# A change to a kernel

A Trainium2 kernel in Tile. Each change is traced through the code before it is run; then its result is given, and at the end why.

## The inputs

From the reference program:

~~~python
D_MODEL = 2048
BATCH = 1
SEQ = 256
DEPTH = 1
N_MEM = 256
EPS = 1e-5
D_MIX = D_MODEL
D_A = D_MIX // 2
D_B = D_MIX - D_A
CHUNK = 128
A_GROUPS = 8
A_GROUP_DIM = D_A // A_GROUPS
HEAD_DIM = 64
B_Q_HEADS = D_B // HEAD_DIM
B_KV_HEADS = 2
B_GROUP = B_Q_HEADS // B_KV_HEADS
WINDOW = 128
BLOCK = 128
X_HEADS = 4
X_HEAD_DIM = D_MODEL // X_HEADS
D_FF = 5632
IN_COLS = 2 * D_A + D_B + 2 * B_KV_HEADS * HEAD_DIM
NEG = -1e30
kernel_name = "hybrid_sgu_swa_sink_macaron_layer"
_drawn_inputs = setup_inputs
def setup_inputs(seed: int = 0) -> dict:
    key = jax.random.key(seed)
    ks = jax.random.split(key, 32)
    L, D, F = DEPTH, D_MODEL, D_FF
    def nrm(k, shape, scale):
        return jax.random.normal(k, shape, dtype=jnp.float32) * scale
    def gain(k, shape):
        return 1.0 + 0.05 * jax.random.normal(k, shape, dtype=jnp.float32)
    return {
        "x": nrm(ks[0], (BATCH, SEQ, D), 1.0),
        "mem": nrm(ks[1], (BATCH, N_MEM, D), 1.0),
        "g_ffn1": gain(ks[2], (L, D)),
        "w1_gate": nrm(ks[3], (L, D, F), D ** -0.5),
        "w1_up": nrm(ks[4], (L, D, F), D ** -0.5),
        "w1_down": nrm(ks[5], (L, F, D), F ** -0.5),
        "g_mix": gain(ks[6], (L, D)),
        "w_in": nrm(ks[7], (L, D, IN_COLS), D ** -0.5),
        "g_v": gain(ks[8], (L, D_A)),
        "w_s": nrm(ks[9], (L, A_GROUPS, CHUNK, CHUNK), 0.5 * CHUNK ** -0.5),
        "b_s": 1.0 + 0.1 * jax.random.normal(ks[10], (L, A_GROUPS, CHUNK), dtype=jnp.float32),
        "sinks": nrm(ks[11], (L, B_Q_HEADS), 0.5),
        "g_a_out": gain(ks[12], (L, D_A)),
        "g_b_out": gain(ks[13], (L, D_B)),
        "w_out": nrm(ks[14], (L, D_MIX, D), D_MIX ** -0.5),
        "g_x": gain(ks[15], (L, D)),
        "g_mem": gain(ks[16], (L, D)),
        "w_xq": nrm(ks[17], (L, D, D), D ** -0.5),
        "w_xkv": nrm(ks[18], (L, D, 2 * D), D ** -0.5),
        "w_xo": nrm(ks[19], (L, D, D), D ** -0.5),
        "g_ffn2": gain(ks[20], (L, D)),
        "w2_gate": nrm(ks[21], (L, D, F), D ** -0.5),
        "w2_up": nrm(ks[22], (L, D, F), D ** -0.5),
        "w2_down": nrm(ks[23], (L, F, D), F ** -0.5),
        "g_final": gain(ks[24], (D,)),
    }
def setup_inputs(seed=0):
    import zlib
    import numpy as np
    out = dict(_drawn_inputs(seed))
    spreads = {}
    factors = {'g_v': 7.448, 'sinks': 4.316, 'g_x': 8.0, 'g_mem': 8.0, 'g_ffn2': 3.952}
    for name, (base, spread) in spreads.items():
        noise = np.random.default_rng([zlib.crc32(name.encode()), seed]).standard_normal(out[name].shape)
        drawn = base * np.exp(spread * noise) if base else spread * noise
        out[name] = __import__('jax').numpy.asarray(drawn.astype(out[name].dtype))
    for name, factor in factors.items():
        out[name] = (out[name] * factor).astype(out[name].dtype)
    return out
~~~

## The kernel

This version passes the check below. Parts that the changes do not touch are left out, as marked.

~~~python
from contextlib import ExitStack
import concourse.bass as bass
import concourse.tile as tile
from concourse import mybir
from concourse.masks import make_identity
from concourse._compat import with_exitstack
F32 = mybir.dt.float32
F32R = mybir.dt.float32r
AF = mybir.ActivationFunctionType
ALU = mybir.AluOpType
AX = mybir.AxisListType
P = 128
T = 256
TB = 2
D = 2048
DA = 1024
EPS = 1e-5
WARM = 11
NEG = -1e30
NG = D // 512
PINNED = {mybir.EngineType.PE}
G_FFN1, G_MIX, G_X, G_MEM, G_FFN2, G_Y, B_S = 0, 16, 32, 48, 64, 80, 96
N_SMALL = 104
# ... lines 24 to 46 left out
):
    nc = tc.nc
    ctx.enter_context(tc.manual_schedule(engines=PINNED))
    const = ctx.enter_context(tc.tile_pool(name="const", bufs=1))
    stream = ctx.enter_context(tc.tile_pool(name="stream", bufs=2))
    fp = ctx.enter_context(tc.tile_pool(name="fp", bufs=14))
    mid = ctx.enter_context(tc.tile_pool(name="mid", bufs=12))
    tmp = ctx.enter_context(tc.tile_pool(name="tmp", bufs=6))
    tiny = ctx.enter_context(tc.tile_pool(name="tiny", bufs=4))
    acc = ctx.enter_context(tc.tile_pool(name="acc", bufs=4, space=bass.MemoryType.PSUM))
    trp = ctx.enter_context(tc.tile_pool(name="trp", bufs=4, space=bass.MemoryType.PSUM))
    uid = [0]
    def nm(s):
        uid[0] += 1
        return f"{s}_{uid[0]}"
    def m4(s):
        return mid.tile([P, 1024], F32, tag="m4", name=nm(s))
    def s2(s):
        return tmp.tile([P, 512], F32, tag="s2", name=nm(s))
    def bank(s):
        return trp.tile([P, 512], F32, tag="tr", name=nm(s))
    sm = const.tile([P, N_SMALL], F32, name="sm")
    nc.scalar.dma_start(sm, small)
    ones = const.tile([P, P], F32, name="ones")
    nc.vector.memset(ones, 1.0)
    def silu_table():
        t = tiny.tile([P, 1], F32, tag="warmed", name=nm("warmed"))
        return nc.scalar.activation(t, ones[:, :1], AF.Silu)
# ... lines 75 to 78 left out
    ident = const.tile([P, P], F32, name="ident")
    make_identity(nc, ident)
    snk = const.tile([P, 16], F32, name="snk")
    nc.gpsimd.dma_start(snk, sinks.to_broadcast([P, 16]))
    mhalf = const.tile([P, 2], F32, name="mhalf")
    nc.gpsimd.memset(mhalf, -0.5)
    band = const.tile([P, 256], F32, name="band")
# ... lines 86 to 94 left out
    h = const.tile([P, TB, D], F32, name="h")
    def rstd_of(parts, n, width, nt=TB):
        ss = tiny.tile([P, nt], F32, tag="ss", name=nm("ss"))
        if n > 1:
            nc.vector.tensor_reduce(out=ss, in_=parts, axis=AX.X, op=ALU.add)
        else:
            ss = parts.rearrange("p t n -> p (t n)")
        ms = tiny.tile([P, nt], F32, tag="ms", name=nm("ms"))
        nc.vector.tensor_scalar(ms, ss, 1.0 / width, EPS, op0=ALU.mult, op1=ALU.add)
        rs = tiny.tile([P, nt], F32, tag="rs", name=nm("rs"), bufs=8)
        nc.gpsimd.tensor_tensor(rs, ms, mhalf[:, :nt], ALU.pow)
        return rs
    def square_into(parts_ap, src, width):
        junk = s2("junk")
        nc.scalar.activation(junk[:, :width], src, AF.Square, accum_out=parts_ap)
    def split_scaled(hi, lo, src, g):
        nc.scalar.activation(hi, src, AF.Copy, scale=g)
        nc.vector.scalar_tensor_tensor(
            out=lo, in0=src, scalar=g, in1=hi.bitcast(F32), op0=ALU.mult, op1=ALU.subtract
        )
    def split(hi, lo, src):
        nc.scalar.copy(hi, src)
        nc.vector.tensor_tensor(lo, src, hi.bitcast(F32), ALU.subtract)
    def products(o, passes):
        for i, (a, b) in enumerate(passes):
            nc.tensor.matmul(o, a, b, start=i == 0, stop=i == len(passes) - 1)
    BASE = {
# ... lines 122 to 126 left out
    SUMS = {"N": (), "C": ("S3", "S5"), "S": ("S3", "S1", "S2", "S4"), "D": ("S3", "S1", "S2", "S4")}
    shared = []
    def form(s):
        return [fp.tile([P, 4, P], F32R, tag=t, name=nm(s + t)) for t in ("fh", "fl")]
    class Pair:
        def __init__(self, s, kind, base=None):
            self.kind = kind
            self.base = base or form(s)
            if kind in "SD":
                self.sums = form(s)
                if kind == "D":
                    self.more = [
                        const.tile([P, 2, P], F32R, tag="more" + t, name=nm(s + "more")) for t in "hl"
# ... lines 140 to 146 left out
        def __getitem__(self, key):
            name, kind = key
            names, part = BASE[self.kind], self.base
            if name not in names:
                names, part = SUMS[self.kind], self.sums
                if kind == "C" and self.kind == "D":
                    names, part = SUMS["C"], self.more
            i = names.index(name)
            return part[0][:, i, :], part[1][:, i, :]
# ... lines 156 to 160 left out
        elif p.kind in "SD":
# ... lines 162 to 174 left out
    def laid(kind, k, tb):
        return BASE[kind].index(f"A{tb + 1}{k + 1}")
    def transposed(s, kind, src):
        ps = bank(s).rearrange("p (k t) -> p k t", k=4)
        for k in range(2):
            for tb in range(TB):
                nc.tensor.transpose(ps[:, laid(kind, k, tb), :], src(tb, k), ident)
        return ps
    def row_tile(kind, v, k):
        return v[:, k::2, :] if kind == "C" else v[:, 2 * k:2 * k + 2, :]
    def pair_from_rows(s, kind, src, gcol):
        ps = transposed(s, kind, src)
        p = Pair(s, kind)
# ... lines 188 to 199 left out
    def rows_of(srcT, i):
        return srcT[i * T:(i + 1) * T, :].rearrange("(k p) t -> p k t", p=P)
    def row_loaded(p, raw, i, k, gcol):
        c = gcol + 2 * i + k
        hi, lo = [row_tile("N", t, k) for t in p.base]
        split_scaled(hi, lo, raw[:, k, :].rearrange("p (b t) -> p b t", b=2), sm[:, c:c + 1])
    def load_blocks(s, kind, srcT, i):
        raw = s2(s + "r").rearrange("p (k t) -> p k t", k=4)
        src = rows_of(srcT, i)
        for tb in range(TB):
            a, b = laid(kind, 0, tb), laid(kind, 1, tb)
            nc.gpsimd.dma_start(raw[:, a:b + 1:b - a, :], src[:, :, tb * P:(tb + 1) * P])
        return raw
    def pair_normalized(s, kind, raw, i, gcol, by_token):
        turned = 1 if kind == "S" else 0
        for k in range(2):
            c = gcol + 2 * i + k
            o = row_tile(kind, raw, k)
            nc.vector.scalar_tensor_tensor(
                out=o, in0=o, scalar=sm[:, c:c + 1], in1=by_token[:, turned:turned + 2, :],
                op0=ALU.mult, op1=ALU.mult,
            )
        p = Pair(s, kind)
        fill(s, p, raw)
        return p
    SLOT = {"B12": 0, "B11": 1, "B22": 2, "B21": 3}
    PRODUCTS = {
# ... lines 227 to 248 left out
    def load(s, w, kind, pieces, between):
        raw = stream.tile([P, 4, 512], F32, tag="raw", name=nm(s + "w"), bufs=3)
        wh = stream.tile([P, 4, 512], F32R, tag="wh", name=nm(s + "wh"))
        wl = stream.tile([P, 4, 512], F32R, tag="wl", name=nm(s + "wl"))
        b = {name: (wh[:, i, :], wl[:, i, :]) for name, i in SLOT.items()}
        if kind == "S":
            nc.sync.dma_start(raw, w)
            t = stream.tile([P, 4, 512], F32, tag="t", name=nm(s + "t"), bufs=1)
# ... lines 257 to 262 left out
            for i, names in enumerate((("T1", "T3"), ("T2", "T4"))):
                th, tl = [
                    stream.tile([P, 2, 512], F32R, tag=f"{n}{i}", name=nm(s + n), bufs=1)
                    for n in ("th", "tl")
                ]
                split(th, tl, t[:, 2 * i:2 * i + 2, :])
                for j, name in enumerate(names):
                    b[name] = th[:, j, :], tl[:, j, :]
        elif pieces:
            for n, i in enumerate(pieces):
                between(n)
                nc.sync.dma_start(raw[:, i, :], w[:, i, :])
                split(wh[:, i, :], wl[:, i, :], raw[:, i, :])
# ... lines 276 to 280 left out
    class Unit:
        def __init__(self, s, kinds, late=("P1", "Q6", "Q7", "R"), alone=(), sparse=False, clear=False):
            self.s = s
            self.late = late if "S" in kinds else ()
            self.kinds = kinds
            self.left = {}
            for kind in kinds:
                for name, *terms in PRODUCTS[kind]:
                    self.left[name] = self.left.get(name, 0) + 3 * len(terms)
            self.alone = alone
            self.sparse = sparse
            self.clear = clear
            self.gate_first = False
            self.begun = set()
            self.kept = []
            self.banks = {}
        def __getitem__(self, name):
            return self.banks[name]
        def multiply(self, kind, p, b, by_bank):
            steps, behind = self.passes(kind, p, b, by_bank)
            self.run(steps + behind)
            chunks_done[self.s] = chunks_done.get(self.s, 0) + 1
        def multiply_two(self, first, second, between):
            steps = [self.passes("N", p, b, True)[0] for p, b in (first, second)]
            half = len(steps[0]) // 2
            for tb in range(TB):
                for k in range(tb * half, (tb + 1) * half, half // 2):
                    for s in steps:
                        self.run(s[k:k + half // 2])
                between(tb)
        def passes(self, kind, p, b, by_bank):
            steps, behind = [], []
            order = PRODUCTS[kind]
            if self.gate_first and by_bank:
                p2, q3, r, q4 = order
                if self.begun:
                    order = p2, q3, q4, r
                else:
                    order = [(x[0], x[k]) for k in (1, 2) for x in (p2, q4, q3, r)]
            for name, *terms in order:
                if name not in self.banks:
                    pool, tag = (trp, "tr") if name in self.late else (acc, "acc")
                    self.banks[name] = pool.tile([P, 512], F32, tag=tag, name=nm(self.s + name))
                for an, bn in terms:
                    (ah, al), (bh, bl) = p[an, kind], b[bn]
                    steps += [(name, ah, bh), (name, al, bh)]
                    last = steps if by_bank or (kind == "S" and bn[0] == "B") else behind
                    last.append((name, ah, bl))
            return steps, behind
        def run(self, steps):
            for n, (name, x, y) in enumerate(steps):
                self.left[name] -= 1
                nc.tensor.matmul(
                    self.banks[name], x, y, start=name not in self.begun, stop=self.left[name] == 0
                )
                self.begun.add(name)
                if n % 6 == 5:
                    side_step()
    side = []
    now = [0]
    held = [False]
    ends = [None]
    def side_add(gen):
        side.append([now[0], gen])
    def side_run(item):
        try:
            item[0] = now[0] + next(item[1])
        except StopIteration:
            side.remove(item)
    tight = [False]
    piece = [0]
    def side_step():
        now[0] += 1
        if ends[0] is not None and now[0] > ends[0]:
            return
        if not held[0] and not (tight[0] and now[0] < piece[0] + 3):
            for item in side:
                if item[0] <= now[0]:
                    piece[0] = now[0]
                    side_run(item)
                    return
    def until(done):
        while not done():
            side_run(side[0])
    def have(pairs, i):
        until(lambda: pairs[i] is not None)
        return pairs[i]
    pending = []
    later = []
    def flush():
        while pending:
            run, post = pending.pop(0)
            run()
            if post is not None:
                with tc.high_priority():
                    post()
    def turn(run, post):
        flush()
        pending.append((run, post))
        for n, f in [x for x in later if x[0] == 0]:
            f()
        later[:] = [(n - 1, f) for n, f in later if n]
    def push(u, i, w, p, post=None, pieces=None, beside=None, before=None, ending=None):
        if before is not None and i:
            before(i)
        b = load(u.s, w, u.kinds[i], pieces, lambda n: before(i, n) if i == 0 else None)
        if beside is not None:
            beside(i)
        def run():
            first, last = [f("S") if "S" in u.kinds else -1 for f in (u.kinds.find, u.kinds.rfind)]
            if u.late and all(name in u.left for name in u.late):
                held[0] = first <= i <= last
                ends[0] = now[0] + 2 if u.clear and i == first - 1 else None
            held[0] = held[0] or i in u.alone
            tight[0] = u.sparse and first <= i <= last
            if ending is None:
                u.multiply(u.kinds[i], p(), b, i in (0, len(u.kinds) - 1))
            elif not u.kept:
                u.kept.append((p(), b))
            else:
                u.multiply_two(u.kept[0], (p(), b), ending)
            held[0] = False
            ends[0] = None
        turn(run, post)
    BLOCKS = (("P2", 0, 0), ("Q3", 0, 1), ("R", 1, 1), ("Q4", 1, 0))
    def unit(s, w, cb, pairs, late, beside=None, alone=()):
        u = Unit(s, "N" * 8, alone=alone)
        for i in range(8):
            push(
                u, i, w[i, cb], lambda i=i: have(pairs, i),
                (lambda: late({(tb, j): u[name] for name, tb, j in BLOCKS})) if i == 7 else None,
                beside=beside,
            )
    def narrow_unit(s, w, pairs, late, beside):
        ps = []
        for c in range(2):
            raw = stream.tile([P, 8, 256], F32, tag="raw", name=nm(s + "w"), bufs=3)
            wh = stream.tile([P, 8, 256], F32R, tag="wh", name=nm(s + "wh"))
            wl = stream.tile([P, 8, 256], F32R, tag="wl", name=nm(s + "wl"))
# ... lines 420 to 422 left out
            def run(c=c, wh=wh, wl=wl):
                if c == 0:
                    ps.extend(acc.tile([P, 512], F32, tag="acc", name=nm(s)) for _ in range(TB))
                for k in range(8):
                    p = have(pairs, (c * 8 + k) // 2)
                    side_step()
                    for tb in range(TB):
                        hi, lo = p[f"A{tb + 1}{k % 2 + 1}", "N"]
                        for i, (x, y) in enumerate(((hi, wh), (lo, wh), (hi, wl))):
                            nc.tensor.matmul(
                                ps[tb][:, :256], x, y[:, k, :],
                                start=c + k + i == 0, stop=c == 1 and k == 7 and i == 2,
                            )
            turn(run, (lambda: late(ps)) if c == 1 else None)
    KINDS = "DCSCSCSC"
    FEWER, MORE = "CCSCSCSC", "SCSCSCSC"
    ORDER = ((0, 1, 2, 3, 4, 5, 6, 7), (0, 1, 3, 2, 4, 5, 6, 7))
    KINDS_M = "CCSCSCSC"
    KINDS_MIX = "CCCSCCSC"
    KINDS_X = "CCCSCCSC"
    KINDS_O = "NNNSNSNN"
    HALVES_O = ("NNNNNSNN", "NNNSNSNN")
    LATE_O = ("P1", "Q5", "Q6", "Q7")
    KINDS_D = "NNSNSNSN" + "NSNSNSN" + "NNSNSNN"
    def seven_early(u, got):
        for name in ("p1", "v", "z"):
            got[name] = s2(u.s + name)
        nc.scalar.copy(got["p1"], u["P1"])
        nc.vector.tensor_tensor(got["v"], u["Q6"], got["p1"], ALU.subtract)
        nc.vector.tensor_tensor(got["z"], u["Q7"], got["v"], ALU.add)
    def seven_late(u, got, dst):
        p1, v, z = got["p1"], got["v"], got["z"]
        nc.vector.tensor_tensor(dst(0, 0), u["P2"], p1, ALU.add)
        nc.vector.tensor_tensor(dst(1, 1), u["Q5"], z, ALU.add)
        nc.vector.tensor_tensor(v, u["Q5"], v, ALU.add)
        nc.vector.tensor_tensor(dst(0, 1), u["Q3"], v, ALU.add)
        nc.vector.tensor_tensor(dst(1, 0), u["Q4"], z, ALU.subtract)
    def seven_unit(s, kinds, w, cb, pairs, dst, late=None, beside=None, alone=()):
        u = Unit(s, kinds, alone=alone, sparse=True)
        got = {}
        def end():
            if dst is None:
                at = {(0, 0): got["p1"], (1, 1): s2(s), (0, 1): got["v"], (1, 0): got["z"]}
                seven_late(u, got, lambda tb, j: at[tb, j])
                late(at)
                return
            seven_late(u, got, dst)
            if late is not None:
                late()
        for i in range(8):
            push(
                u, i, w[i, cb], lambda i=i: have(pairs, i),
                lambda i=i: (i == kinds.rindex("S") and seven_early(u, got), i == 7 and end()),
                beside=beside,
            )
    def adds(s, c, j0, on_block=None):
        def hb(tb, j):
            return h[:, tb, (j0 + j) * 512:(j0 + j + 1) * 512]
        def add(into, src, tb, j, op=ALU.add):
            nc.vector.scalar_tensor_tensor(
                out=into, in0=src, scalar=c, in1=hb(tb, j), op0=ALU.mult, op1=op
            )
        def early(u):
            p1, v, z = s2(s + "p1"), s2(s + "v"), s2(s + "z")
            nc.scalar.activation(p1, u["P1"], AF.Copy, scale=c)
            nc.vector.scalar_tensor_tensor(
                out=v, in0=u["Q6"], scalar=c, in1=p1, op0=ALU.mult, op1=ALU.subtract
            )
            nc.vector.scalar_tensor_tensor(
                out=z, in0=u["Q7"], scalar=c, in1=v, op0=ALU.mult, op1=ALU.add
            )
            for j, tb in ((1, 0), (1, 1)):
                add(hb(tb, j), u["Q5"], tb, j)
            def rest():
                nc.vector.tensor_tensor(hb(0, 0), hb(0, 0), p1, ALU.add)
                nc.vector.tensor_tensor(hb(0, 1), hb(0, 1), v, ALU.add)
                nc.vector.tensor_tensor(hb(1, 1), hb(1, 1), z, ALU.add)
                nc.vector.tensor_tensor(hb(1, 0), hb(1, 0), z, ALU.subtract)
            if on_block is None:
                later.append((2, rest))
            else:
                later.append((0, rest))
        def late(u, blocks=range(TB)):
            for name, tb, j in BLOCKS:
                if tb in blocks:
                    add(hb(tb, j), u[name], tb, j)
                    if on_block is not None:
                        on_block(j0 + j, tb)
        return early, late
    def added_unit(s, w, cb, pairs, on_block):
        kinds = HALVES_O[cb]
        u = Unit(s, kinds, LATE_O, clear=True)
        early, end = adds(s, 1.0, 2 * cb, on_block)
        last = len(kinds) - 1
        for i in range(len(kinds)):
            push(
                u, i, w[i, cb],
                lambda i=i: (have(pairs, 7 if i == kinds.index("S") else i), pairs[i])[1],
                lambda i=i: early(u) if i == kinds.rindex("S") else end(u) if i == last else None,
            )
    def ffn(s, get, rs, wgu, wd, on_block, first=None, on_token_block=None):
        acts = [None] * 22
        pairs = [None] * 22
        def rows_done(c, rows_):
            a = m4(s + "a").rearrange("p (q k t) -> p q k t", q=2, k=4)
            def work():
                for q in range(2):
                    yield 6 if q == 0 else 1
                    ps = transposed(
                        s + "a", KINDS_D[2 * c + q],
                        lambda tb, k: rows_[tb][:, (2 * q + k) * P:(2 * q + k + 1) * P],
                    )
                    nc.scalar.copy(a[:, q], ps)
                    acts[2 * c + q] = a[:, q]
            side_add(work())
        def gated(up, sg, r, tb):
            nc.scalar.activation(
                sg[1], sg[0], AF.Silu, scale=1.0 if r is None else r[:, tb:tb + 1]
            )
            if r is None:
                nc.vector.tensor_tensor(sg[1], up, sg[1], ALU.mult)
            else:
                nc.vector.scalar_tensor_tensor(
                    out=sg[1], in0=up, scalar=r[:, tb:tb + 1], in1=sg[1], op0=ALU.mult, op1=ALU.mult
                )
        def inner(i):
            if pairs[i] is None:
                raw = have(acts, i)
                pairs[i] = Pair(s + "a", KINDS_D[i])
                fill(s + "a", pairs[i], raw)
        def gu_unit(c):
            got = {}
            def late(u):
                r = rs()
                c22 = s2(s + "u")
                at = {(0, 0): got["p1"], (1, 1): c22, (0, 1): got["v"], (1, 0): got["z"]}
                seven_late(u, got, lambda tb, j: at[tb, j])
                gated(at[0, 1], (at[0, 0], at[0, 0]), r, 0)
                gated(c22, (at[1, 0], at[1, 0]), r, 1)
                rows_done(c, (at[0, 0], at[1, 0]))
# ... lines 563 to 567 left out
            for i in range(8):
                push(
# ... lines 570 to 573 left out
                    beside=lambda i: (
                        first[2](8 + i) if first is not None and c == 1
                        else rs() if (c, i) == (0, 5) else inner(i - 5) if c == 10 and i >= 5 else None
                    ),
                )
        def plain_gu_unit(c):
            pairs_, before, prep, rs0 = first
            u = Unit(s + "g", "N" * 8, alone=(7,))
            u.gate_first = True
            def late():
                r = rs0()
                sg = [s2(s + "sg") for _ in range(TB)]
                for tb, (g, up) in enumerate((("P2", "Q3"), ("Q4", "R"))):
                    gated(u[up], (u[g], sg[tb]), r, tb)
                rows_done(c, sg)
            pieces = {0: (1, 0, 3, 2), 1: (1, 3, 0, 2)}
            for i in range(8):
                push(
                    u, i, wgu[i, c], lambda i=i: have(pairs_, i), late if i == 7 else None,
                    pieces=pieces.get(i), beside=prep, before=before,
                )
        for c in range(11):
            if first is not None and c == 0:
                plain_gu_unit(c)
            else:
# ... lines 599 to 601 left out
        seq = [i for t in turns for i in t]
        at = 0
        for n, idx in enumerate(turns):
            half = n % 2
            kinds = "".join(KINDS_D[i] for i in idx)
            u = Unit(s + "d", kinds)
            early, late = adds(s + "d", 0.5, 2 * half, on_block if n > 1 else None)
            for q, i in enumerate(idx):
                at += 1
                def ahead(q, at=at, kinds=kinds):
                    inner(seq[min(at, len(seq) - 1)])
                    todo = [j for j in seq[at + 1:at + 7] if pairs[j] is None]
                    if kinds[q] == "N" and todo:
                        inner(todo[0])
                ending = None
                if on_token_block is not None and n == 3 and q >= len(kinds) - 2:
                    def ending(tb, u=u, late=late):
                        with tc.high_priority():
                            late(u, (tb,))
                            on_token_block(tb)
                push(
                    u, q, wd[i, half], lambda i=i: (inner(i), pairs[i])[1],
                    lambda q=q, u=u, early=early, late=late, kinds=kinds, ending=ending:
                        (q == kinds.rindex("S") and early(u),
                         q == len(kinds) - 1 and ending is None and late(u)),
                    beside=ahead, ending=ending,
                )
    def next_norm(s, gcol, kinds="NNNNNNNN"):
        mixed = "S" in kinds
        parts = tiny.tile([P, TB, NG], F32, tag="parts", name=nm("parts"))
        pairs = [None] * 8
        done = [0] * NG
        st = {}
        def on_block(j, tb):
            square_into(parts[:, tb, j:j + 1], h[:, tb, j * 512:(j + 1) * 512], 512)
            done[j] += 1
            if not mixed:
                if done[j] == TB:
                    make(j, lambda tb, c: h[:, tb, c:c + P])
            elif j < 2:
                if done[0] + done[1] == 2 * TB:
                    st["est"] = rstd_of(parts[:, :, :2], 2, 1024)
                    def first():
                        yield 2
                        for i in range(2):
                            scaled(i)
                    side_add(first())
            elif done[j] == TB:
                scaled(j)
        def scaled(j):
            r = m4(s + "s").rearrange("p (b c) -> p b c", b=TB)
            for tb in range(TB):
                nc.scalar.activation(
                    r[:, tb], h[:, tb, j * 512:(j + 1) * 512], AF.Copy, scale=st["est"][:, tb:tb + 1]
                )
            make(j, lambda tb, c: r[:, tb, c - j * 512:c - j * 512 + P])
        def make(j, src):
            def work():
                for i in (2 * j, 2 * j + 1):
                    yield 4 if i % 2 == 0 and mixed else 1
                    pairs[i] = pair_from_rows(
                        s, kinds[i], lambda tb, k: src(tb, (2 * i + k) * P), gcol + 2 * i
                    )
            side_add(work())
        def rs():
            if "rs" not in st:
                st["rs"] = rstd_left(parts, st["est"]) if mixed else rstd_of(parts, NG, D)
            return st["rs"]
        return pairs, on_block, rs
    def rstd_left(parts, est):
        ss = tiny.tile([P, TB], F32, tag="ss", name=nm("ss"))
        nc.vector.tensor_reduce(out=ss, in_=parts, axis=AX.X, op=ALU.add)
        ms = tiny.tile([P, TB], F32, tag="ms", name=nm("ms"))
        nc.vector.tensor_scalar(ms, ss, 1.0 / D, EPS, op0=ALU.mult, op1=ALU.add)
        nc.vector.tensor_tensor(ms, ms, est, ALU.mult)
        nc.vector.tensor_tensor(ms, ms, est, ALU.mult)
        rs = tiny.tile([P, TB], F32, tag="rs", name=nm("rs"), bufs=8)
        nc.gpsimd.tensor_tensor(rs, ms, mhalf, ALU.pow)
        return rs
    n0 = []
    n1 = [None] * 8
    parts1 = tiny.tile([P, TB, NG], F32, tag="parts", name=nm("parts"))
# ... lines 684 to 686 left out
    def first_pairs(i, piece=None):
        if i % 2 == 0 and not piece:
            quad[:] = [
                mid.tile([P, 2, 4, P], F32R, tag="m4", name=nm("n0" + t)) for t in ("h", "l")
# ... lines 691 to 701 left out
    def prep1(i):
# ... lines 703 to 712 left out
        for j in {6:(0,),8:(1,),10:(2,),12:(3,)}.get(i, ()):
            normalized(j)
    def blocks_of_x(j0):
        for j in (j0, j0 + 1):
            cols = slice(j * 512, (j + 1) * 512)
            nc.sync.dma_start(h[:, :, cols], x[:, cols].rearrange("(b p) d -> p b d", p=P))
    def normalized(j):
        r = m4("n1s").rearrange("p (b c) -> p b c", b=TB)
        for tb in range(TB):
# ... lines 722 to 724 left out
        def work():
            for q in range(2):
                yield 3 if q == 0 else 1
                n1[2 * j + q] = pair_from_rows(
                    "n1", KINDS[2 * j + q],
                    lambda tb, k: r[:, tb, (2 * q + k) * P:(2 * q + k + 1) * P],
                    G_FFN1 + 4 * j + 2 * q,
                )
# ... lines 733 to 741 left out
    partsm = tiny.tile([P, TB, NG], F32, tag="parts", name=nm("parts"))
    loaded = []
    def beside_queries(i):
        if i == 3:
            rs2_()
        if loaded:
            for tb, mr in enumerate(loaded):
                square_into(partsm[:, tb, i // 2 - 1:i // 2], mr, 512)
            loaded.clear()
        if i % 2 and i < 8:
            j = i // 2
            for tb in range(TB):
                loaded.append(s2("mr"))
                nc.gpsimd.dma_start(loaded[tb], mem[tb * P:(tb + 1) * P, j * 512:(j + 1) * 512])
    qs = [m4("qs") for _ in range(TB)]
    qT = [None] * 2
    def late_q(pq):
        rs2 = rs2_()
        for name, tb, j in BLOCKS:
            nc.scalar.activation(
                qs[tb][:, j * 512:(j + 1) * 512], pq[tb, j], AF.Copy, scale=rs2[:, tb:tb + 1]
            )
        side_add(queries())
# ... lines 765 to 780 left out
    by_token = const.tile([P, 3, P], F32, name="by_token")
    def spread():
        rsm = rstd_of(partsm, NG, D)
        yield 2
        dg = s2("dg")[:, :T].rearrange("p (b t) -> p b t", b=TB)
        for tb in range(TB):
            nc.vector.tensor_scalar_mul(dg[:, tb, :], ident, rsm[:, tb:tb + 1])
        yield 4
        ps = bank("by_token")[:, :T]
        for tb in range(TB):
            nc.tensor.matmul(ps[:, tb * P:(tb + 1) * P], ones, dg[:, tb, :], start=True, stop=True)
        nc.scalar.copy(by_token[:, :2, :].rearrange("p b t -> p (b t)"), ps)
        nc.scalar.copy(by_token[:, 2, :], ps[:, :P])
# ... lines 794 to 796 left out
    def beside_kv(c):
        if c == 0:
            beside_queries(8)
        else:
            side_add(spread())
    def late_kv(pkv):
        rs2 = rs2_()
        for tb in range(TB):
# ... lines 805 to 816 left out
    def keys():
        yield 3
        pk = bank("kTp")
        for g in range(2):
            for tb in range(TB):
                nc.tensor.transpose(
                    pk[:, (g * TB + tb) * P:(g * TB + tb + 1) * P],
                    kd[tb][:, g, :, :].rearrange("p a d -> p (a d)"), ident,
                )
        nc.vector.tensor_copy(kT.rearrange("p g t -> p (g t)"), pk)
    yb = [m4("yb") for _ in range(TB)]
    partsb = tiny.tile([P, TB, 2], F32, tag="partsb", name="partsb")
    attended = []
    def attend(lane):
        yield 6 + 3 * lane
        until(lambda: qT[1] is not None)
        for n in range(TB):
# ... lines 834 to 838 left out
            den = tiny.tile([P, 8], F32, tag="den", name=nm("den"))
            esk = tiny.tile([P, 8], F32, tag="esk", name=nm("esk"))
            for q0 in [b + par for par in range(2) for b in range(0, 8, 2 * per)]:
# ... lines 842 to 859 left out
                mx = tiny.tile([P, 4], F32, tag="mx", name=nm("mx"))
# ... lines 861 to 864 left out
                nmx = tiny.tile([P, 4], F32, tag="nmx", name=nm("nmx"))
# ... lines 866 to 910 left out
    partsv = tiny.tile([P, TB, 2], F32, tag="partsv", name="partsv")
    rsv = []
    def late_v(pv_):
        rs2 = rs2_()
        for name, tb, j in BLOCKS:
            nc.scalar.activation(
                v[tb][:, j * 512:(j + 1) * 512], pv_[tb, j], AF.Gelu, scale=rs2[:, tb:tb + 1]
            )
        for name, tb, j in BLOCKS:
            later.append((1, lambda tb=tb, j=j: square_into(
                partsv[:, tb, j:j + 1], v[tb][:, j * 512:(j + 1) * 512], 512
            )))
        later.append((1, lambda: rsv.append(rstd_of(partsv, 2, DA))))
    seven_unit("v", KINDS_MIX, w_in, 1, n2, None, late_v, alone=(7,))
    def beside_u(i):
        if i == 4:
            for tb in range(TB):
                nc.vector.scalar_tensor_tensor(
                    out=v[tb], in0=v[tb], scalar=rsv[0][:, tb:tb + 1], in1=gv, op0=ALU.mult, op1=ALU.mult
                )
        beside_mT(i)
    def beside_mT(i):
        if loaded:
            mT[i - 2] = pair_normalized("mT", KINDS_M[i - 2], loaded.pop(), i - 2, G_MEM, by_token)
        if 1 <= i <= 8:
            loaded.append(load_blocks("mT", KINDS_M[i - 1], memT, i - 1))
    ya = [m4("u") for _ in range(TB)]
    partsa = tiny.tile([P, TB, 2], F32, tag="partsa", name="partsa")
    ny = [None] * 8
    def late_u(pu):
        rs2 = rs2_()
        for name, tb, j in BLOCKS:
            nc.scalar.activation(
                ya[tb][:, j * 512:(j + 1) * 512], pu[tb, j], AF.Gelu, scale=rs2[:, tb:tb + 1]
            )
        side_add(gate())
    unit("u", w_in, 0, n2, late_u, beside_u, alone=(0,7))
    YFORMS = (9, 10, 11, 16, 16, 17, 17, 18)
    def y_pairs(s, rows_, parts, gcol, k0):
        rs = rstd_of(parts, 2, DA)
        yield 2
        for tb in range(TB):
# ... lines 953 to 963 left out
        for name, tb, j in BLOCKS:
# ... lines 965 to 987 left out
    def late_mv0(ps):
        for name, tb, j in BLOCKS:
            nc.scalar.copy(mv[j][:, tb * 512:(tb + 1) * 512], ps[tb, j])
    unit("mv0", w_xkv, 2, mT, late_mv0, lambda i: beside_mT(8 + i) if i < 2 else None)
    seven_unit("mv1", KINDS_M, w_xkv, 3, mT, lambda tb, j: mv[2 + j][:, tb * 512:(tb + 1) * 512])
    def m4r(s):
        return mid.tile([P, 1024], F32R, tag="m4", name=nm(s))
    def split4(s, src):
        hi, lo = m4r(s), m4r(s)
        split(hi, lo, src)
        return hi, lo
    mk = [None] * 4
    def memory_keys(hd, rows_):
        flat = m4("mkT")
        dst = flat.rearrange("p (k t) -> p k t", k=4)
        for half in range(2):
            yield 1 if half else 4
            pv = bank("mkTp").rearrange("p (k t) -> p k t", k=2)
            for i in range(2):
                for tb in range(TB):
                    c = (2 * half + i) * P
                    nc.tensor.transpose(pv[:, i, tb * P:(tb + 1) * P], rows_[tb][:, c:c + P], ident)
            nc.vector.tensor_copy(dst[:, 2 * half:2 * half + 2, :], pv)
        mk[hd] = flat
    def key_rows(cb):
        kr = [[s2("mk") for _ in range(TB)] for _ in range(2)]
        def late(ps=None):
            if ps is not None:
                for name, tb, j in BLOCKS:
                    nc.scalar.copy(kr[j][tb], ps[tb, j])
            for j in range(2):
                side_add(memory_keys(2 * cb + j, kr[j]))
        return kr, late
    for cb in range(2):
# ... lines 1022 to 1025 left out
    for cb in range(2):
        added_unit("wo", w_out, cb, ny, on3)
    XS = float(512 ** -0.5)
    xo = [None] * 8
    def attend_memory(hd, rows_):
        qh, ql = [m4r("xqT").rearrange("p (k t) -> p k t", k=4) for _ in range(2)]
        for half in range(2):
# ... lines 1033 to 1044 left out
        for tb in range(TB):
# ... lines 1046 to 1048 left out
        mx = tiny.tile([P, TB], F32, tag="xmx", name=nm("xmx"))
# ... lines 1050 to 1052 left out
        den = tiny.tile([P, TB], F32, tag="xden", name=nm("xden"))
        for tb in range(TB):
# ... lines 1055 to 1059 left out
        for tb in range(TB):
# ... lines 1061 to 1069 left out
        ph, pl = [
            tmp.tile([P, 512], F32R, tag="s2", name=nm("xpTs")).rearrange("p (b t) -> p b t", b=2)
# ... lines 1072 to 1075 left out
        for half in range(2):
# ... lines 1077 to 1096 left out
            yield 1
    def late_xq(cb, at):
        rs = rs3_()
        for j in range(2):
            for tb in range(TB):
                nc.scalar.activation(at[tb, j], at[tb, j], AF.Copy, scale=rs[:, tb:tb + 1])
            side_add(attend_memory(2 * cb + j, [at[tb, j] for tb in range(TB)]))
    for cb in range(2):
        seven_unit(
            "xq", KINDS_X, w_xq, cb, n3, None, lambda at, cb=cb: late_xq(cb, at),
            lambda i: rs3_() if i == 3 else None,
        )
    shared.clear()
    n4, on4, rs4_ = next_norm("n4", G_FFN2, KINDS)
    for cb in range(2):
        added_unit("xo", w_xo, cb, xo, on4)
    tc.keep_in_program_order(silu_table())
    gf = []
    for j in range(2):
        g = m4("gf")
        nc.gpsimd.dma_start(g, rows[1:2, j * 1024:(j + 1) * 1024].to_broadcast([P, 1024]))
        gf.append(g)
    partsf = [tiny.tile([P, NG], F32, tag="partsf", name=nm("partsf")) for _ in range(TB)]
    hg = [[m4("hg") for _ in range(2)] for _ in range(TB)]
    known = [tiny.tile([P, 1], F32, tag="known", name=nm("known")) for _ in range(TB)]
    summed = [[] for _ in range(TB)]
    def on_final(j, tb):
        part = partsf[tb][:, j:j + 1]
        square_into(part, h[:, tb, j * 512:(j + 1) * 512], 512)
        summed[tb].append(part)
        if len(summed[tb]) == 2:
            nc.vector.tensor_tensor(known[tb], *summed[tb], ALU.add)
        elif len(summed[tb]) == 3:
            nc.vector.tensor_tensor(known[tb], known[tb], part, ALU.add)
            nc.vector.tensor_scalar(known[tb], known[tb], 1.0 / D, EPS, op0=ALU.mult, op1=ALU.add)
        if j < 2:
            scaled_by_gain(tb, j)
    def scaled_by_gain(tb, j):
        half = slice((j % 2) * 512, (j % 2 + 1) * 512)
        nc.vector.tensor_tensor(
            hg[tb][j // 2][:, half], h[:, tb, j * 512:(j + 1) * 512], gf[j // 2][:, half], ALU.mult
        )
    def finished(tb):
        ms = tiny.tile([P, 1], F32, tag="ms", name=nm("ms"))
        nc.vector.tensor_scalar(
            ms, summed[tb][-1], 1.0 / D, known[tb], op0=ALU.mult, op1=ALU.add
        )
        rs = tiny.tile([P, 1], F32, tag="rs", name=nm("rs"), bufs=8)
        nc.gpsimd.tensor_tensor(rs, ms, mhalf[:, :1], ALU.pow)
        for j in range(2, NG):
            scaled_by_gain(tb, j)
        rows_ = slice(tb * P, (tb + 1) * P)
        first, last = hg[tb]
        at = 512 * tb
        nc.scalar.activation(last[:, at:], last[:, at:], AF.Copy, scale=rs)
        nc.scalar.dma_start(out[rows_, 1024 + at:], last[:, at:])
        nc.vector.tensor_scalar_mul(first, first, rs)
        nc.sync.dma_start(out[rows_, :1024], first)
        if at:
            nc.vector.tensor_scalar_mul(last[:, :at], last[:, :at], rs)
            nc.sync.dma_start(out[rows_, 1024:1024 + at], last[:, :at])
    ffn("f2", lambda i: have(n4, i), rs4_, w2_gu, w2_down, on_final, on_token_block=finished)
    flush()
def kernel(**inputs):
# ... lines 1161 to 1163 left out
    a = {k: np.asarray(v) for k, v in inputs.items()}
    def cols(g):
        return g.reshape(-1, P).T
    x = a["x"].reshape(T, D)
    mem = a["mem"].reshape(T, D)
    g_y = np.concatenate([a["g_a_out"][0], a["g_b_out"][0]])
    small = np.concatenate(
        [cols(a["g_ffn1"][0]), cols(a["g_mix"][0]), cols(a["g_x"][0]), cols(a["g_mem"][0]),
         cols(a["g_ffn2"][0]), cols(g_y), a["b_s"][0].T], axis=1,
    )
    rows = np.zeros((2, D), a["g_final"].dtype)
# ... lines 1175 to 1186 left out
    def chunks(w, ncol):
        kt = 2048 // ncol
        r, c = w.shape
        return w.reshape(r // (kt * P), kt, P, c // ncol, ncol).transpose(0, 3, 2, 1, 4)
    def quads(w1, w2):
        r, c = w1.shape
        v = np.stack([w1, w2]).reshape(2, r // T, 2, P, c // 512, 512)
        v = v.transpose(1, 4, 3, 2, 0, 5)[:, :, :, :, ::-1]
        return v.reshape(r // T, c // 512, P, 4, 512)
    def halves(w):
        r, c = w.shape
        v = w.reshape(r, c // 1024, 2, 512)
        return quads(v[:, :, 0].reshape(r, c // 2), v[:, :, 1].reshape(r, c // 2))
# ... lines 1200 to 1211 left out
    args = [
        nc.dram_tensor(k, v.shape, mybir.dt.from_np(v.dtype), kind="ExternalInput").ap()
        for k, v in arrays.items()
    ]
    args.append(nc.dram_tensor("out", (T, D), F32, kind="ExternalOutput").ap())
# ... lines 1217 to 1221 left out
~~~

## The check

Each version is built for the chip and then run in the instruction-level simulator with its race detector on. The run must end, and the outputs must be finite and agree with the reference within bounds. A version can fail by a data race, a semaphore race, a deadlock, NaN or inf, wrong values, a read of memory that it has not written, or a refusal by the build. The simulator fills memory that was never written with NaN and refuses most reads of bytes that still belong to an earlier tile. Tile gives a tile its slot at its first write; tiles of one tag take their slots in the order in which the code first writes them, while other ready work may be reordered; a deadlock over slots is found when the kernel is built. The race detector takes semaphore waits and drains, with what follows from them, as order. Queue order serves between TensorE's matmuls and transposes, except in the row-tile case below; on another engine it does not order a compute instruction's write after an earlier compute instruction's read, whatever the distance. It also counts as data races, when nothing orders them, two engines on one PSUM bank and 32-partition quadrant, reads included; two matmuls from different row tiles of one tiling mode into one bank and quadrant; and two Pool instructions in which different Q7 cores both read or both write the same 16 partitions, the cores being counted from each operand's start partition. A wait on an engine's compute instruction covers its earlier compute instructions. Most reads of SBUF or PSUM bytes last written under another tensor's name are refused, padding included.

## Change 1, to the kernel above

~~~diff
--- before.py
+++ after.py
@@ -302,12 +302,23 @@
             chunks_done[self.s] = chunks_done.get(self.s, 0) + 1
         def multiply_two(self, first, second, between):
             steps = [self.passes("N", p, b, True)[0] for p, b in (first, second)]
-            half = len(steps[0]) // 2
-            for tb in range(TB):
-                for k in range(tb * half, (tb + 1) * half, half // 2):
-                    for s in steps:
-                        self.run(s[k:k + half // 2])
-                between(tb)
+            each = len(steps[0]) // 4
+            all_, *halves = slice(0, 512), slice(0, 256), slice(256, 512)
+            last, *of = BLOCKS[-1]
+            between(*of, all_, self.banks[last], False)
+            for n, (name, tb, j) in enumerate(BLOCKS):
+                ours = [s[n * each:(n + 1) * each] for s in steps]
+                if n < 3:
+                    for s in ours:
+                        self.run(s)
+                    between(tb, j, all_, self.banks[name])
+                if n < 3:
+                    continue
+                for cols in halves:
+                    own = bank(self.s)[:, :256]
+                    passes = [x for s in ours for x in s]
+                    products(own, [(x, y[:, cols]) for _, x, y in passes])
+                    between(tb, j, cols, own)
         def passes(self, kind, p, b, by_bank):
             steps, behind = [], []
             order = PRODUCTS[kind]
@@ -476,11 +487,11 @@
                 beside=beside,
             )
     def adds(s, c, j0, on_block=None):
-        def hb(tb, j):
-            return h[:, tb, (j0 + j) * 512:(j0 + j + 1) * 512]
-        def add(into, src, tb, j, op=ALU.add):
+        def hb(tb, j, cols=slice(0, 512)):
+            return h[:, tb, (j0 + j) * 512 + cols.start:(j0 + j) * 512 + cols.stop]
+        def add(into, src):
             nc.vector.scalar_tensor_tensor(
-                out=into, in0=src, scalar=c, in1=hb(tb, j), op0=ALU.mult, op1=op
+                out=into, in0=src, scalar=c, in1=into, op0=ALU.mult, op1=ALU.add
             )
         def early(u):
             p1, v, z = s2(s + "p1"), s2(s + "v"), s2(s + "z")
@@ -492,7 +503,7 @@
                 out=z, in0=u["Q7"], scalar=c, in1=v, op0=ALU.mult, op1=ALU.add
             )
             for j, tb in ((1, 0), (1, 1)):
-                add(hb(tb, j), u["Q5"], tb, j)
+                add(hb(tb, j), u["Q5"])
             def rest():
                 nc.vector.tensor_tensor(hb(0, 0), hb(0, 0), p1, ALU.add)
                 nc.vector.tensor_tensor(hb(0, 1), hb(0, 1), v, ALU.add)
@@ -502,17 +513,20 @@
                 later.append((2, rest))
             else:
                 later.append((0, rest))
-        def late(u, blocks=range(TB)):
+        def late(u):
             for name, tb, j in BLOCKS:
-                if tb in blocks:
-                    add(hb(tb, j), u[name], tb, j)
-                    if on_block is not None:
-                        on_block(j0 + j, tb)
-        return early, late
+                add(hb(tb, j), u[name])
+                if on_block is not None:
+                    on_block(j0 + j, tb)
+        def part(tb, j, cols, src, last):
+            add(hb(tb, j, cols), src)
+            if last:
+                on_block(j0 + j, tb, cols)
+        return early, late, part
     def added_unit(s, w, cb, pairs, on_block):
         kinds = HALVES_O[cb]
         u = Unit(s, kinds, LATE_O, clear=True)
-        early, end = adds(s, 1.0, 2 * cb, on_block)
+        early, end, _ = adds(s, 1.0, 2 * cb, on_block)
         last = len(kinds) - 1
         for i in range(len(kinds)):
             push(
@@ -605,7 +619,7 @@
             half = n % 2
             kinds = "".join(KINDS_D[i] for i in idx)
             u = Unit(s + "d", kinds)
-            early, late = adds(s + "d", 0.5, 2 * half, on_block if n > 1 else None)
+            early, late, part = adds(s + "d", 0.5, 2 * half, on_block if n > 1 else None)
             for q, i in enumerate(idx):
                 at += 1
                 def ahead(q, at=at, kinds=kinds):
@@ -615,10 +629,11 @@
                         inner(todo[0])
                 ending = None
                 if on_token_block is not None and n == 3 and q >= len(kinds) - 2:
-                    def ending(tb, u=u, late=late):
+                    def ending(tb, j, cols, src, last=True, part=part):
                         with tc.high_priority():
-                            late(u, (tb,))
-                            on_token_block(tb)
+                            part(tb, j, cols, src, last)
+                            if last and (j, cols.stop) == (1 - tb, 512):
+                                on_token_block(tb)
                 push(
                     u, q, wd[i, half], lambda i=i: (inner(i), pairs[i])[1],
                     lambda q=q, u=u, early=early, late=late, kinds=kinds, ending=ending:
@@ -1116,35 +1131,46 @@
         g = m4("gf")
         nc.gpsimd.dma_start(g, rows[1:2, j * 1024:(j + 1) * 1024].to_broadcast([P, 1024]))
         gf.append(g)
-    partsf = [tiny.tile([P, NG], F32, tag="partsf", name=nm("partsf")) for _ in range(TB)]
+    partsf = [tiny.tile([P, NG + 1], F32, tag="partsf", name=nm("partsf")) for _ in range(TB)]
     hg = [[m4("hg") for _ in range(2)] for _ in range(TB)]
     known = [tiny.tile([P, 1], F32, tag="known", name=nm("known")) for _ in range(TB)]
     summed = [[] for _ in range(TB)]
-    def on_final(j, tb):
-        part = partsf[tb][:, j:j + 1]
-        square_into(part, h[:, tb, j * 512:(j + 1) * 512], 512)
+    behind = [[] for _ in range(TB)]
+    final = [None] * TB
+    def on_final(j, tb, cols=slice(0, 512)):
+        n = len(summed[tb])
+        part = partsf[tb][:, n:n + 1]
+        square_into(part, h[:, tb, j * 512 + cols.start:j * 512 + cols.stop], cols.stop - cols.start)
         summed[tb].append(part)
-        if len(summed[tb]) == 2:
+        if n == 1:
             nc.vector.tensor_tensor(known[tb], *summed[tb], ALU.add)
-        elif len(summed[tb]) == 3:
-            nc.vector.tensor_tensor(known[tb], known[tb], part, ALU.add)
             nc.vector.tensor_scalar(known[tb], known[tb], 1.0 / D, EPS, op0=ALU.mult, op1=ALU.add)
-        if j < 2:
-            scaled_by_gain(tb, j)
-    def scaled_by_gain(tb, j):
-        half = slice((j % 2) * 512, (j % 2 + 1) * 512)
+        elif n < 3 + tb:
+            nc.vector.tensor_scalar(known[tb], part, 1.0 / D, known[tb], op0=ALU.mult, op1=ALU.add)
+        else:
+            nc.scalar.activation(known[tb], part, AF.Identity, scale=1.0 / D, bias=known[tb])
+        if n < 3:
+            scaled_by_gain(tb, j, cols)
+            if tb == 1 and n == 2:
+                stored(0)
+        else:
+            behind[tb].append((j, cols))
+    def scaled_by_gain(tb, j, cols):
+        at = slice((j % 2) * 512 + cols.start, (j % 2) * 512 + cols.stop)
         nc.vector.tensor_tensor(
-            hg[tb][j // 2][:, half], h[:, tb, j * 512:(j + 1) * 512], gf[j // 2][:, half], ALU.mult
+            hg[tb][j // 2][:, at], h[:, tb, j * 512 + cols.start:j * 512 + cols.stop],
+            gf[j // 2][:, at], ALU.mult,
         )
     def finished(tb):
-        ms = tiny.tile([P, 1], F32, tag="ms", name=nm("ms"))
-        nc.vector.tensor_scalar(
-            ms, summed[tb][-1], 1.0 / D, known[tb], op0=ALU.mult, op1=ALU.add
-        )
         rs = tiny.tile([P, 1], F32, tag="rs", name=nm("rs"), bufs=8)
-        nc.gpsimd.tensor_tensor(rs, ms, mhalf[:, :1], ALU.pow)
-        for j in range(2, NG):
-            scaled_by_gain(tb, j)
+        nc.gpsimd.tensor_tensor(rs, known[tb], mhalf[:, :1], ALU.pow)
+        for j, cols in behind[tb]:
+            scaled_by_gain(tb, j, cols)
+        final[tb] = rs
+        if tb:
+            stored(tb)
+    def stored(tb):
+        rs = final[tb]
         rows_ = slice(tb * P, (tb + 1) * P)
         first, last = hg[tb]
         at = 512 * tb
~~~

### Trace

**Step 1. The diff, hunk by hunk.**
- `multiply_two`: the two half loops become four per-name groups. Q4's last passes go to two new `bank(self.s)` tiles (pool `trp`, tag `tr`), and bank Q4 is read first.
- `adds`: `hb` takes `cols`, `add` takes `(into, src)`, `late` loses `blocks`, and a new `part` appears.
- `added_unit`: unpacks three values.
- `ffn`: `ending` takes `(tb, j, cols, src, last)`.
- Tail: `partsf` grows from 4 to 5 columns. `on_final` has new branches on `n` that write `known[tb]`. `scaled_by_gain` takes `cols`, `finished` reads `known[tb]` directly, and `stored` is split off.

**Step 2. Grouping in `multiply_two`.** `passes("N", p, b, True)` appends three steps per term. With `each = len(steps[0]) // 4` and the old quarters of `half // 2`, each name owns one quarter. The unpacking `p2, q3, r, q4 = order` gives the order P2, Q3, R, Q4, which is also that of `BLOCKS`. The old code called `between(0)` after P2 and Q3, which agrees. The PRODUCTS table is left out. With two terms per name, each is 6, and n = 0 takes steps 0 to 5 of both chunks, n = 2 takes 12 to 17, n = 3 takes 18 to 23.

**Step 3. Is Q4's sum still whole?** The opening call is `between(1, 0, all_, banks["Q4"], False)`, which adds 0.5 × Q4 as accumulated by the earlier chunks. After it, nothing writes that bank, because n = 3 uses `own`. Each half then receives 12 products with `y[:, cols]`, `start` on the first and `stop` on the last, and 0.5 × `own` is added to columns 0:256 and 256:512 of the block. All terms are covered once. The Q4 group never sees `stop`. The Trainium skill's PSUM page says `last_mm` has no observable effect and that a synchronised read of a partial sum in mid-group is allowed, so the value is sound. Tile orders the VectorE read after the matmuls.

**Step 4. Slots for `own`.** `trp` has four banks. The unit's R holds one, and P1, Q6, Q7 are read by `early(u)` after the last S chunk, so their banks come free before the last two N chunks. Two `own` tiles therefore find banks. Each is padded to a full bank, so the first product's clearing of the bank's bits touches no other group, and the second half's matmuls write a bank different from the one VectorE reads. The operands are [P,128] against [P,256], a width that `narrow_unit` also multiplies. No slot cycle appears in the printed lines.

**Step 5. `part` and `ending`.** For tb = 0, j = 0 the test `(j, cols.stop) == (1 - tb, 512)` compares (0, 512) with (1, 512) and is false. Q3 gives (1, 512), true, so `finished(0)` runs. R at tb = 1 gives (1, 512) against (0, 512), false. Q4's first half gives (0, 256), false, and its second (0, 512), true. The first call has `last=False`, so it triggers neither. `rest`, appended with count 0, is issued in the turn after `early`, before the final chunk's run, so it also precedes these reads of `h`.

**Step 6. Order of `on_final` calls.** Turn n = 2 goes through `late`, and BLOCKS gives (j, tb) = (0,0), (1,0), (1,1), (0,1). Turn n = 3 gives (2,0), (3,0), (3,1), (2,1) columns 0:256, (2,1) columns 256:512. So tb 0 sees n = 0..3 and tb 1 sees n = 0..4. The five columns of `partsf` hold index 4.

**Step 7. `known[tb]` over those calls.** Here `n = len(summed[tb])` is taken before the append, so the first call has n = 0.
- n = 0: `if n == 1` is false. `elif n < 3 + tb` is 0 < 3, true. The instruction issued is `nc.vector.tensor_scalar(known[tb], part, 1.0 / D, known[tb], ...)`.
- n = 1: `known` is written from the two parts, then scaled and given EPS.
- n = 2: `known` gains part/D.
- n = 3: for tb 0 the ScalarE Identity adds the last part; for tb 1 it is VectorE, and n = 4 takes ScalarE.

Who writes `known[0]` before the n = 0 instruction reads it as its pointer scalar? The tile is made by `tiny.tile([P, 1], F32, tag="known", ...)`, and the printed lines between that and the first `on_final` contain no memset, DMA or engine write to it. Only `on_final` writes it. The old code did nothing at length 1, since its branches were `== 2` and `== 3`; the new `elif` has no lower bound. The read is therefore of four bytes per partition never written under this name. It is certain on every schedule.

**Step 8. Does the bad value reach the output?** At n = 1 `tensor_tensor(known[tb], *summed[tb], ALU.add)` overwrites `known` without reading it, so the final arithmetic would be right. The fault is the read itself. The tag's slots are not shared with other tags, and two tiles in four slots means no earlier tile was there, so the bytes are the simulator's NaN fill. A refusal of that read, or a NaN written to `known`, comes at this instruction.

**Step 9. The rest of the tail.** `stored(0)` is called at tb = 1, n = 2, which is R's call, after `finished(0)` set `final[0]`. `behind[0]` is [(3, all)], `behind[1]` two halves of block 2, so all four blocks of each `hg[tb]` are scaled before `stored(tb)`. The Identity activation with `bias=known[tb]` is a [P,1] pointer and legal. The Pool `pow` reads `known` after that ScalarE write through a Tile dependency. None of these adds a fault.

**Step 10. Weighing.** The only fault found is the n = 0 branch, which reads `known[tb]` before any write, at the second feed-forward's third down turn. It is certain, and wrong final values are not expected because n = 1 overwrites it. The forecast is a failure by a read of unwritten memory, with a NaN reported on the way as the nearest alternative.

Verdict before the run: it reads memory that it has not written, or goes out of bounds (chance of passing: 4 in 100).

### Result

The version read memory that it had not written, or went out of bounds.

~~~text
RuntimeError: Attempt to read data for sbuf tensor known_2129_10893 (id: 1797) accessed memory that's uninitialized
~~~

## Trying a fix

Step 7 found this fault. The message names `known_2129_10893`, a tile of tag `known`: at n = 0 the branch `elif n < 3 + tb:` takes it as pointer scalar before any write. The repair to try keeps n = 0 out of both later branches while n = 1 still writes first.

~~~diff
--- before.py
+++ after.py
@@ -1146,7 +1146,7 @@
             nc.vector.tensor_tensor(known[tb], *summed[tb], ALU.add)
             nc.vector.tensor_scalar(known[tb], known[tb], 1.0 / D, EPS, op0=ALU.mult, op1=ALU.add)
-        elif n < 3 + tb:
+        elif 1 < n < 3 + tb:
             nc.vector.tensor_scalar(known[tb], part, 1.0 / D, known[tb], op0=ALU.mult, op1=ALU.add)
-        else:
+        elif n:
             nc.scalar.activation(known[tb], part, AF.Identity, scale=1.0 / D, bias=known[tb])
         if n < 3:
~~~

With n = 0 excluded from both branches, the sum at n = 1 is the first access of `known[tb]`; n = 2 and up add the remaining parts once each, so the mean square is whole. The first fault may have hidden another: the two `own` banks among four `tr` slots, the open Q4 group, or the in-place Identity with its bias pointer. Each looks sound on the printed lines, so a pass is likely. Chance of passing: 86 in 100.

The patched version stopped with an error in the simulator.

~~~text
RuntimeError: Attempt to read from psum tensor f2dQ4_3098_15929 but that data is in the middle of an accumulation group. 
~~~

### A second try, on top of the first

The first fault is gone: `known` is no longer named, and the fault it hid now shows. The message, cut after "group.", names `f2dQ4_3098_15929`, bank Q4 of a second feed-forward down unit. The only early read of it is `between(*of, all_, self.banks[last], False)` in the turn n = 3. `Unit.__init__` counts in `left` three matmuls per term over all chunks, and `run` sets `stop` only at zero. The diff sends Q4's passes of the last two N chunks to `own`, so at that read `left["Q4"]` still holds 2 × 3 × its N terms, and no matmul had stopped the group. Step 3 noted the missing `stop` and wrongly let it pass. The repair to try takes those passes out of the count before the first matmul, so that the last real one stops; moving the read would not close the group.

~~~diff
--- before.py
+++ after.py
@@ -620,4 +620,7 @@
             kinds = "".join(KINDS_D[i] for i in idx)
             u = Unit(s + "d", kinds)
+            if on_token_block is not None and n == 3:
+                name, *terms = PRODUCTS["N"][-1]
+                u.left[name] -= 2 * 3 * len(terms)
             early, late, part = adds(s + "d", 0.5, 2 * half, on_block if n > 1 else None)
             for q, i in enumerate(idx):
~~~

The count now reaches zero at the last matmul that writes bank Q4, so its group is closed when VectorE reads it; P2, Q3 and R keep their counts and stop after both chunks. The patch rests on Q4 being the last entry of `PRODUCTS["N"]`, as the unpacking in `passes` shows. What remains is a fault later in the tail, such as the halves of `own` or the in-place Identity, and neither shows one in the code. Chance of passing: 88 in 100.

The patched version passed the check.

The run confirms that both edits together pass; it was not made on a chip. The second edit was tried only on top of the first. With it the group in bank Q4 stops at the last matmul that writes it, as the simulator asks, with no order added and no overlap or part of the change given up. It changes only the `stop` mark of that matmul, not the sums or the order of the instructions, so it meets the check's rule and removes no fault that a chip would meet. That the entry taken from `PRODUCTS["N"]` is Q4 rests on a left-out table, though the unpacking in `passes` supports it.

## Why change 1 failed

The check's text gives the rule that decides the first fault: a read of memory that the version has not written fails it. The passing kernel's branches asked for length 2 and length 3, so length 1 left `known[tb]` alone.

The second rule comes from the second message: with matmuls issued as here, the simulator refuses a read of PSUM data that is in the middle of an accumulation group, and only a matmul with `stop` set closes the group. Before the change every pass counted in `left` was also issued into its own bank, and `late` read Q4 after the last of them.

On a chip the output should be unharmed (not run): at n = 1 `nc.vector.tensor_tensor(known[tb], *summed[tb], ALU.add)` overwrites `known[tb]` without reading it, and the later reads, those of the `tensor_scalar` behind it, the later branches and the `pow` in `finished`, come after. For the second fault, the Trainium skill's PSUM page gives `last_mm` no observable effect and allows a synchronised read in mid-group.

The trace in hindsight. Step 7 decided the first run. Recounted: calls n = 0..3 for tb 0 and n = 0..4 for tb 1, five `partsf` columns. Step 8's two possible outcomes are settled: the read was refused. Step 3 saw that Q4's group never gets its `stop` but passed it on the chip's rule alone; the run after the first try shows that the check refuses it. The patched version takes Q4's diverted passes off `u.left`. Step 2's two terms per name, and with them 12 products per half, agree with the printed line in `passes` that takes `x[k]` for k in (1, 2), but the PRODUCTS table itself is left out, and the patch takes the count from it.

To carry over. When a running count is moved from after an append to before it and `==` branches become ranges or `else`, evaluate every branch at the count's first value, and check that an accumulator read there has already been written. When passes are sent to another bank, recount what sets `stop` on the old one, so that its group is closed before it is read, as the simulator asks.
